# A change to a kernel

A Trainium2 kernel in raw Bass. Each change is traced through the code before it is run; then its result is given, and at the end why.

## The inputs

From the reference program:

~~~python
D_MODEL = 1024
BATCH = 1
SEQ = 256
DEPTH = 2
HEAD_DIM = 64
NSA_HEADS = 8
NSA_KV_HEADS = 2
NSA_GROUP = NSA_HEADS // NSA_KV_HEADS
NSA_WIDTH = NSA_HEADS * HEAD_DIM
KV_WIDTH = NSA_KV_HEADS * HEAD_DIM
CMP_LEN = 32
CMP_STRIDE = 16
CMP_HIDDEN = 2 * HEAD_DIM
SEL_BLOCK = 64
N_SELECT = 16
WINDOW = 512
Q_BLOCK = 128
MASK_VALUE = -1e30
SEL_FORCE = 1e6
CONV_WIDTH = 256
CONV_K = 3
HGRN_HEADS = 4
HGRN_WIDTH = HGRN_HEADS * HEAD_DIM
HGRN_CHUNK = 64
LB_FLOOR = 1e-30
MIX_WIDTH = NSA_WIDTH + CONV_WIDTH + HGRN_WIDTH
ROPE_THETA = 10000.0
MEM_LEN = 256
CROSS_HEADS = 4
CROSS_WIDTH = CROSS_HEADS * HEAD_DIM
N_GROUPS = 4
EXPERTS_PER_GROUP = 8
N_EXPERTS = N_GROUPS * EXPERTS_PER_GROUP
EXPERT_TOP_K = 2
D_EXPERT = 512
RMS_EPS = 1e-6
IN_SIZES = (NSA_WIDTH, KV_WIDTH, KV_WIDTH, KV_WIDTH, KV_WIDTH, KV_WIDTH, KV_WIDTH, NSA_HEADS * 3,
            CONV_WIDTH, CONV_WIDTH, CONV_WIDTH, HGRN_WIDTH, HGRN_WIDTH, HGRN_WIDTH, HGRN_WIDTH)
IN_WIDTH = sum(IN_SIZES)
def setup_inputs(seed: int = 0) -> dict:
    key = jax.random.key(seed)
    ks = jax.random.split(key, 24)
    f32 = jnp.float32
    def nrm(k, shape, scale):
        return jax.random.normal(k, shape, f32) * scale
    def gain(k, shape):
        return 1.0 + 0.1 * jax.random.normal(k, shape, f32)
    D = D_MODEL
    return {
        'x': nrm(ks[0], (BATCH, SEQ, D), 1.0),
        'mem': nrm(ks[1], (BATCH, MEM_LEN, D), 1.0),
        'w_in': nrm(ks[2], (DEPTH, D, IN_WIDTH), D ** -0.5),
        'conv_w': nrm(ks[3], (DEPTH, CONV_K, CONV_WIDTH), CONV_K ** -0.5),
        'cmp_pe': nrm(ks[4], (DEPTH, 2, CMP_LEN, HEAD_DIM), 0.02),
        'cmp_w1': nrm(ks[5], (DEPTH, 2, CMP_LEN * HEAD_DIM, CMP_HIDDEN), (CMP_LEN * HEAD_DIM) ** -0.5),
        'cmp_w2': nrm(ks[6], (DEPTH, 2, CMP_HIDDEN, HEAD_DIM), CMP_HIDDEN ** -0.5),
        'hgrn_lb_logits': nrm(ks[7], (DEPTH, HGRN_WIDTH), 1.0),
        'hgrn_norm': gain(ks[8], (DEPTH, HGRN_WIDTH)),
        'w_out': nrm(ks[9], (DEPTH, MIX_WIDTH, D), MIX_WIDTH ** -0.5),
        'cross_wq': nrm(ks[10], (DEPTH, D, CROSS_WIDTH), D ** -0.5),
        'cross_wkv': nrm(ks[11], (DEPTH, D, 2 * CROSS_WIDTH), D ** -0.5),
        'cross_wo': nrm(ks[12], (DEPTH, CROSS_WIDTH, D), CROSS_WIDTH ** -0.5),
        'router_group_w': nrm(ks[13], (DEPTH, D, N_GROUPS), D ** -0.5),
        'router_group_b': nrm(ks[14], (DEPTH, N_GROUPS), 0.01),
        'router_expert_w': nrm(ks[15], (DEPTH, D, N_EXPERTS), D ** -0.5),
        'router_expert_b': nrm(ks[16], (DEPTH, N_EXPERTS), 0.01),
        'expert_w_gate_up': nrm(ks[17], (DEPTH, N_EXPERTS, D, 2 * D_EXPERT), D ** -0.5),
        'expert_w_down': nrm(ks[18], (DEPTH, N_EXPERTS, D_EXPERT, D), D_EXPERT ** -0.5),
        'norm_mix': gain(ks[19], (DEPTH, D)),
        'norm_cross': gain(ks[20], (DEPTH, D)),
        'norm_mem': gain(ks[21], (DEPTH, D)),
        'norm_ffn': gain(ks[22], (DEPTH, D)),
        'norm_final': gain(ks[23], (D,)),
    }
def setup_inputs(seed=0):
    import zlib
    import numpy as np
    out = dict(_drawn_inputs(seed))
    spreads = {}
    factors = {'cmp_pe': 2.998, 'router_group_b': 4.522}
    for name, (base, spread) in spreads.items():
        noise = np.random.default_rng([zlib.crc32(name.encode()), seed]).standard_normal(out[name].shape)
        drawn = base * np.exp(spread * noise) if base else spread * noise
        out[name] = jnp.asarray(drawn.astype(out[name].dtype))
    for name, factor in factors.items():
        out[name] = (out[name] * factor).astype(out[name].dtype)
    return out
~~~

## The kernel

This version passes the check below. Parts that the changes do not touch are left out, as marked.

~~~python
from contextlib import ExitStack
import concourse.bass as bass
from concourse import mybir
F32 = mybir.dt.float32
BF16 = mybir.dt.bfloat16
U8 = mybir.dt.uint8
I32 = mybir.dt.int32
ALU = mybir.AluOpType
ACT = mybir.ActivationFunctionType
AX = mybir.AxisListType.X
P = 128
D = 1024
EPS = 1e-6
LB_FLOOR = 1e-30
HD = 64
KV = 2
GRP = 4
# ... lines 18 to 25 left out
GROUPS = [(br, tt, i, n) for tt, heads in enumerate((((0, 4),), ((0, 2), (2, 2)))) for br in ("sel", "win")
          for i, n in heads]
NN = len(GROUPS)
GROUPS += [("cross", tt, 0, 2) for tt in range(2)]
NG = len(GROUPS)
USES = {
    0: ["xT1", "dg_0", "lv1_0", "lv2_0", "lv4_0", "lv8_0", "cc", "lv16_0", "lv32_0", "ch", "lv64_0", "off_0",
        "wo0", "wo2", "yT0", "cq0", "yT2", "co0", "co2", "zT2"],
    1: ["xT2", "dg_1", "lv1_1", "lv2_1", "lv4_1", "cb", "lv8_1", "lv16_1", "hg", "lv32_1", "lv64_1", "off_1", "hi",
        "wo1", "wo3", "yT1", "yT3", "cq1", "co1", "co3", "zT3", "pos"],
    2: ["xT3", "rsrow", "cmph", "vwgl", "cmp_s_0"] + [f"s{n}_0" for n in range(NN)] + ["av"]
       + [f"s{n}_0" for n in range(NN, NG)],
    3: ["xT0", "hf", "ksvs", "cmpo", "cmp_s_1"] + [f"s{n}_1" for n in range(NG)],
    4: ["hq", "hidT", "rk", "cmp_t"] + [f"t{n}_0" for n in range(NG)] + ["zT0"],
    5: ["ckv", "rq0"] + [f"t{n}_1" for n in range(NN)] + ["hot"] + [f"t{n}_1" for n in range(NN, NG)] + ["zT1"],
    6: ["q0", "rq1", "o6", "xo0", "rt"],
# ... lines 42 to 48 stand in the diff
LAST_USE = ["memk", "hq", "ksvs", "q1", "cmph", "cmpo", "cc", "hi", "hg", "wo2", "wo3", "co3"]
N_SETUP = 2
MEM_BANKS = [0, 4, 5, 6]
# ... lines 52 to 57 left out
def hymba(nc, L, x, mem, w_units, w_gu, w_dn, norm_final,
          params, lb_logits, consts, masks, out):
    T = 256
    DEPTH = L
    E = w_gu.shape[1]
    PAIRS = E // 2
# ... lines 64 to 66 left out
    with ctx:
# ... lines 68 to 75 left out
        xhat = sb("xhat", [P, 2, 1024])
# ... lines 77 to 80 left out
        par = sb("par", [P, DEPTH, NPAR])
        lb_in = sb("lb_in", [P, DEPTH, 2])
        lbf = sb("lbf", [P, DEPTH, 2])
        oml = sb("oml", [P, DEPTH, 2])
        small = sb("small", [P, 254])
        posv = sb("posv", [P, 2, PAIRS, BLOCKS])
        gates = sb("gates", [P, 2, PAIRS, BLOCKS])
        order_i = sb("order_i", [1, E], I32)
        npass_i = sb("npass_i", [1, 2], I32)
# ... lines 90 to 112 left out
        G_MIX, G_CROSS, G_MEM, G_FFN, CONVW, PE_C, HNORM, RBIAS, RW = 0, 8, 16, 24, 32, 38, 70, 72, 108
# ... lines 114 to 153 left out
        def probs(n):
            if n < NN:
                return probs_b if n % 2 else probs_a
            return flatx[:, 0:1024] if n % 2 else rest[:, 1024:2048]
        def pT_of(n):
            return pT if n < NN else flatx[:, 1024:2048]
# ... lines 160 to 162 left out
        gate = sb("gate", [P, 2, 24])
        cvw = sb("cvw", [P, 6])
        (ssq, rs, hsum, hrs, lbt, cmx, csum, crr) = cut(small[:, 0:92], [2, 2, 8, 8, 24, 16, 16, 16])
# ... lines 166 to 171 stand in the diff
            rest[:, :], [8 * ROWS, 1024, 768, 768, 384, 2 * ROWS, 2 * ROWS, 256])
        xg = xg_b.rearrange("p (k s) -> p k s", k=8)
        pm = pm_b.rearrange("p (t e s) -> p t e s", t=2, e=BLOCKS)
# ... lines 175 to 193 left out
        gain_row = memT[:, :, :].rearrange("p k t -> p (k t)")[:, 0:D]
# ... lines 195 to 200 left out
        efilled_of = [[sem(f"ebank{b}_filled_{l}") for b in range(8)] for l in range(DEPTH)]
        edrained_of = [[sem(f"ebank{b}_drained_{l}") for b in range(8)] for l in range(DEPTH)]
        dloaded = [sem(f"dense{s}_loaded") for s in range(3)]
        eloaded_of = [[sem(f"expert{s}_loaded_{l}") for s in range(6)] for l in range(DEPTH)]
        odd_loaded_of = [[sem(f"odd_expert{s}_loaded_{l}") for s in range(3)] for l in range(DEPTH)]
        vloaded = sem("memory_value_weights_loaded")
        small_read_of = [sem(f"smaller_first_rows_read_{l}") for l in range(DEPTH)]
        half_read_of = [sem(f"gate_up_first_rows_read_{l}") for l in range(DEPTH)]
        events = {}
        def ev(name):
            of = name[0:2] if name in LEVELS_Q or name in LEVELS_K else name
            if of not in events:
                events[of] = sem(of)
            return events[of]
# ... lines 215 to 227 left out
        s_out = sem("out_stored")
        dve_step, pool_step, setup_step = sem("dve_step"), sem("pool_step"), sem("setup_step")
        stepped_of = [sem(f"ranks_stepped_{l}") for l in range(DEPTH)]
        onehot_of = [sem(f"onehot_ready_{l}") for l in range(DEPTH)]
        pg_of = [sem(f"gated_onehot_ready_{l}") for l in range(DEPTH)]
# ... lines 233 to 236 left out
            def link(self, ins):
                self.n += 1
                ins.then_inc(self.sem, 1)
                self.eng.wait_ge(self.sem, self.base + self.n)
                if self.apart:
                    alone(self.eng)
            def close(self):
                assert self.n == self.steps, (str(self.sem), self.n, self.steps)
        def alone(eng):
            eng.nop(nofuse=True)
# ... lines 247 to 279 left out
        def _(sp):
# ... lines 281 to 287 left out
            for l in range(DEPTH):
# ... lines 289 to 304 left out
                sp.wait_ge(ev("h_mix"), l + 1)
# ... lines 306 to 310 left out
                alone(sp)
# ... lines 312 to 314 left out
                alone(sp)
# ... lines 316 to 319 left out
                alone(sp)
                load_of(2, 2, True)
                sp.wait_ge(ev("npass_ready"), l + 1)
                alone(sp)
                npass = sp.value_load(npass_i[0:1, 0:1], min_val=1, max_val=MAXP)
                def first_rows(t, odd, it):
                    sp.wait_ge(small_read, it)
                    alone(sp)
                    load_expert((t + 1) % PAIRS, 1, not odd)
                    sp.wait_ge(half_read, it)
                    alone(sp)
                    load_expert((t + 1) % PAIRS, 0, not odd)
                def other_rows(t, odd, it):
                    sp.wait_ge(efilled[2], it)
                    alone(sp)
                    load_expert(t % PAIRS, 3, odd)
                def down(t, odd, it):
                    sp.wait_ge(efilled[4], it * 2 - 1)
                    alone(sp)
                    load_expert(t % PAIRS, 5, odd)
                    sp.wait_ge(efilled[5], it * 2 - 1)
                    alone(sp)
                    load_expert(t % PAIRS, 4, odd)
                for t in range(1, 1 + STEPS_AHEAD):
# ... lines 344 to 347 left out
                    alone(sp)
# ... lines 349 to 352 left out
                with sp.Fori(STEPS_AHEAD // 2, npass * (PAIRS // 2) - 1) as i:
                    for step in (1, 2):
# ... lines 355 to 359 left out
                        alone(sp)
# ... lines 361 to 364 left out
                down(PAIRS - 1, True, it)
                sp.wait_ge(efilled[3], it + 1)
# ... lines 367 to 375 stand in the diff
                return pe.matmul(out_ap, lhsT=lhsT, rhs=rhs, start=start, stop=stop, skip_group_check=True)
            pe.wait_ge(s_ident, 16)
# ... lines 378 to 384 left out
            n_pairs = None
            for l in range(DEPTH):
                efilled, edrained = efilled_of[l], edrained_of[l]
                half_read, small_read = half_read_of[l], small_read_of[l]
                onehot_ready, pg_ready = onehot_of[l], pg_of[l]
                def wait(name):
                    pe.wait_ge(ev(name), nth(name, l))
                def settled(*uses):
                    for use in {PLACE[use][0]: use for use in sorted(uses, key=lambda u: PLACE[u][1])}.values():
# ... lines 394 to 414 left out
                def turn(prefix, stage, tt, rows=xhat):
                    wait(f"xhat{tt}_{stage}" if rows is xhat else f"h{tt}_{stage}")
                    for j in range(2):
                        bk = bank_free(pe, l, f"{prefix}T{tt * 2 + j}")
                        for d in range(4):
                            k = 4 * j + d
                            ins = pe.transpose(bk[:, d * P:(d + 1) * P], rows[:, tt, k * P:(k + 1) * P], ident)
                        bank_done(ins, f"{prefix}T{tt * 2 + j}")
                if l:
                    for b in (0, 1):
                        pe.wait_ge(edrained_of[l - 1][b], n_pairs + 2)
                    for b in (2, 3):
                        pe.wait_ge(edrained_of[l - 1][b], n_pairs * 2 + 1)
                    pe.wait_ge(edrained_of[l - 1][7], n_pairs * 2 + 1)
# ... lines 429 to 433 left out
                for c in range(2):
                    u = unit_view(0, 8, 256)
                    ins = project_T(bk[:, c * 256:(c + 1) * 256], lambda k: u[:, k, c * P:(c + 1) * P],
# ... lines 437 to 443 stand in the diff
                    for b in (4, 5):
                        pe.wait_ge(edrained_of[l - 1][b], n_pairs * 3 + 1)
                    pe.wait_ge(edrained_of[l - 1][6], n_pairs * 2 + 1)
                settled("xT0", "xT1", "xT2", "xT3")
                unit_loaded(pe, l, 1)
                u = unit_view(1, 8, 512)
                two_T("hf", u, C_HF - C_HQ, xnT)
# ... lines 451 to 453 left out
                bk = bank_free(pe, l, "rsrow")
                for tt in range(2):
                    ins = mm(bk[:, tt * P:(tt + 1) * P], ones, mem_diag[:, tt * P:(tt + 1) * P], True, True)
                bank_done(ins, "rsrow")
# ... lines 458 to 495 left out
                bk = bank_free(pe, l, "ksvs")
                key_T(bk, u, C_KS - C_KC)
                bank_done(columns_N(bk, u, C_KS - C_KC + P, P, 256), "ksvs")
# ... lines 499 to 545 left out
                def scores(n):
                    bks = [bank_free(pe, l, f"s{n}_{v}") for v in range(2)]
                    br, tt, i0, nh = GROUPS[n]
# ... lines 549 to 566 left out
                def turn_probs(n):
                    pe.wait_ge(ev("p_scaled"), l * NG + (n + 1))
# ... lines 569 to 574 left out
                def values(n):
                    wait_drained(pe, l, f"t{n}_0")
                    wait_drained(pe, l, f"t{n}_1")
                    br, tt, i0, nh = GROUPS[n]
# ... lines 579 to 666 left out
                bk = bank_free(pe, l, "av")
# ... lines 668 to 672 left out
                bank_done(ins, "av")
# ... lines 674 to 687 left out
                bank_free(pe, l, "wo0")
                out_proj("wo0", 0, 6, 7, mixT, 0, w_mix(0))
# ... lines 690 to 698 left out
                bank_free(pe, l, "wo1")
                out_proj("wo1", 0, 6, 7, mixT, 0, w_mix(1))
                settled("hot")
                out_proj("wo0", 6, 8, 7, mixT, 0, w_mix(0))
                out_proj("wo1", 6, 8, 7, mixT, 0, w_mix(1))
# ... lines 704 to 718 left out
                def cross_out(tt):
                    settled(f"xo{tt}")
                    for n in range(2):
                        use = f"co{2 * tt + n}"
# ... lines 723 to 740 stand in the diff
                scores(NN + 1)
                bank_free(pe, l, "xo0")
                values(NN)
                cross_out(0)
                turn_probs(NN + 1)
                bank_free(pe, l, "xo1")
                values(NN + 1)
                turn("z", "ffn", 0, h)
# ... lines 749 to 757 left out
                turn("z", "ffn", 1, h)
                bank_done(route(1), "rt")
                wait("chosen")
                bk = bank_free(pe, l, "pos")
# ... lines 762 to 766 left out
                bank_done(ins, "pos")
                for b in range(8):
                    wait_drained(pe, l, USES[b][-1])
                def gather(n, b):
# ... lines 771 to 773 left out
                    for d in range(4 * b, 4 * b + 4):
                        for tt in range(2):
                            ins = mm(banks[d // 4][:, (d % 4) * ROWS:(d % 4 + 1) * ROWS], xhat[:, tt, d * P:(d + 1) * P],
# ... lines 777 to 784 left out
                alone(pe)
                npass = pe.value_load(npass_i[0:1, 0:1], min_val=1, max_val=MAXP)
                def pair(t, odd, slot_of):
# ... lines 788 to 822 left out
                    alone(pe)
# ... lines 824 to 858 left out
                n_pairs = npass * PAIRS
        @block.scalar
        def _(act):
            def copy(out_ap, in_ap, scale=1.0):
                return act.activation(out_ap, in_ap, ACT.Copy, scale=scale)
# ... lines 864 to 868 left out
            n_pairs = None
            for l in range(DEPTH):
                efilled, edrained = efilled_of[l], edrained_of[l]
                def wait(name):
                    act.wait_ge(ev(name), nth(name, l))
                def drain(use, pairs):
                    bk = bank_full(act, l, use)
                    for out_ap, part, scale in pairs:
                        ins = copy(out_ap, part(bk), scale)
# ... lines 878 to 892 stand in the diff
                    for d in range(4):
                        ins = act.activation(xnT[:, 4 + d, tt * P:(tt + 1) * P], bk[:, d * P:(d + 1) * P],
                                             ACT.Identity, scale=pcol(l, gain + 4 + d, 1))
                    bank_drained(ins, f"{prefix}T{2 * tt + 1}")
# ... lines 897 to 900 left out
                act.activation(scratch[:, 33:34], ident[:, 0:1], ACT.Exp)
                if l:
                    for b in (6, 7):
# ... lines 904 to 914 stand in the diff
                    for j in range(1, 4):
                        keep_mem(j)
                    act.wait_ge(s_mem, 16)
                    for tt in range(2):
                        ins = act.activation(mem_sq[:, tt, :], mem_raw[:, tt, :], ACT.Square,
                                             accum_out=mem_ssq[:, tt:tt + 1])
# ... lines 921 to 923 left out
                bk = bank_full(act, l, "hf")
                bank_drained(act.activation(f_b, whole(bk), ACT.Exp, scale=-1.0), "hf")
                bank_drained(drain("hq", [(q_b, whole, HD ** -0.5)]), "hq")
                bank_drained(drain("ksvs", [(kraw[:, 0, :], lambda b: b[:, 0:256], 1.0),
                                            (vv[:, 0:256], lambda b: b[:, 256:512], 1.0)]), "ksvs")
                bank_drained(drain("q0", [(qraw_b[:, 0:512], whole, 1.0)]), "q0")
                bank_drained(drain("q1", [(qraw_b[:, 512:1024], whole, 1.0)]), "q1")
                bk = bank_full(act, l, "cmph")
                act.activation(cmp_e, bk[:, 0:P], ACT.Exp, scale=-1.0).then_inc(ev("cmp_e"), 1)
# ... lines 933 to 939 left out
                bk = bank_full(act, l, "vwgl")
                b3 = bk[:, 0:304].rearrange("p (t c) -> p t c", t=2)
                copy(v_of["win"], b3[:, :, 0:P])
                bank_drained(act.activation(gate[:, :, :], b3[:, :, P:152], ACT.Exp, scale=-1.0), "vwgl")
                def exps(n):
                    nh = GROUPS[n][3]
                    nk = 512 // nh
                    act.wait_ge(ev("max_ready"), l * NG + (n + 1))
                    for v in range(2):
                        bk = banks[PLACE[f"s{n}_{v}"][0]]
                        for j in range(nh):
# ... lines 951 to 957 stand in the diff
                    bank_drained(drain(f"t{n}_0", [(pT_of(n)[:, 0:512], whole, 1.0)]), f"t{n}_0")
                wait("cmp_shifted")
                act.activation(cmpP, cmpP, ACT.Exp,
                               scale=HD ** -0.5).then_inc(ev("cmp_exp"), 1)
# ... lines 962 to 970 left out
                act.activation(hgs_b, whole(bk), ACT.Exp, scale=-1.0)
# ... lines 972 to 986 left out
                bk = bank_full(act, l, "av")
                act.activation(kt0_b, whole(bk), ACT.Square).then_inc(ev("o_squares"), 1)
# ... lines 989 to 991 left out
                for c in range(2):
                    ins = act.activation(mixT[:, 6 + c, :], bk[:, c * 256:(c + 1) * 256], ACT.Identity,
                                         scale=pcol(l, HNORM + c, 1))
                bank_drained(ins, "hot")
                def keep_queries(tt):
# ... lines 997 to 1010 stand in the diff
                exps(NN + 1)
                keep_pT(NN + 1)
                bank_drained(drain("xo1", [(coT[:, :, P:256], lambda b: two(b[:, 0:256]), 1.0)]), "xo1")
                norm("ffn", 0)
                turned("z", G_FFN, 0)
                norm("ffn", 1)
                turned("z", G_FFN, 1)
                for tt in range(2):
                    wait(f"rstd{tt}_ffn")
                    act.activation(xhat[:, tt, :], h[:, tt, :], ACT.Identity,
                                   scale=rs[:, tt:tt + 1]).then_inc(ev(f"xhat{tt}_ffn"), 1)
# ... lines 1022 to 1024 left out
                alone(act)
                npass = act.value_load(npass_i[0:1, 0:1], min_val=1, max_val=MAXP)
                with act.Fori(0, npass * PAIRS) as t:
# ... lines 1028 to 1036 left out
                    act.wait_ge(efilled[5], it * 2 + 1)
                    for q in (0, 2):
                        ins = act.activation(ys[2 * SLOTS:3 * SLOTS, q * 256:(q + 1) * 256],
# ... lines 1040 to 1051 stand in the diff
                for l in range(DEPTH):
                    pool.memset(scratch[:, b + 12 * l:b + 12 * l + 1], 0.0).then_inc(edrained_of[l][b], 1)
            for n, b in enumerate((1, 2, 3, 7)):
                pool.memset(scratch[:, 8 + n:9 + n], 0.0).then_inc(drained[b], 1)
# ... lines 1056 to 1059 left out
            for l in range(DEPTH):
                chain = Chain(pool, pool_step, l * POOL_STEPS, POOL_STEPS, apart=True)
                def wait(name):
                    pool.wait_ge(ev(name), nth(name, l))
                    alone(pool)
                def tt_(out_ap, a, c, op):
                    return pool.tensor_tensor(out_ap, a, c, op)
                wait("h_mix")
# ... lines 1068 to 1074 left out
                if l:
                    wait("xhat1_mix")
# ... lines 1077 to 1092 left out
                for L in HALVES[1:] + [128]:
                    i = (HALVES + [128]).index(L)
                    if i >= 3:
                        bank_full(pool, l, f"lv{L // 4}_1")
# ... lines 1097 to 1108 left out
                    if L == 8:
                        wait_drained(pool, l, "ksvs")
# ... lines 1111 to 1128 left out
                if l + 1 < DEPTH:
                    pool.wait_ge(pg_of[l], 2)
                    alone(pool)
                    gained(xnT[:, :, :], l + 1).then_inc(ev("memG"), 1)
        @block.vector
        def _(dve):
            V = dve
            MUL, ADD, SUB, MAX, MIN, EQ, GT, LT = (ALU.mult, ALU.add, ALU.subtract, ALU.max, ALU.min, ALU.is_equal,
                                                   ALU.is_gt, ALU.is_lt)
            setup = Chain(dve, setup_step, 0, None)
            def bc(ap, *shape):
                return ap.broadcast_to([P, *shape])
# ... lines 1141 to 1152 stand in the diff
                return ins
            dve.wait_ge(s_par, 16)
            for j in range(4):
# ... lines 1156 to 1159 left out
            def set_up():
                dve.wait_ge(ev("mem_squares"), 1)
                setup.link(inverse_root(setup.link, mem_rs, mem_ssq, 1.0 / D))
# ... lines 1163 to 1168 left out
                setup.link(V.tensor_reduce(mx, lb_in[:, :, :].rearrange("p l c -> p c l"), AX, MAX))
                V.tensor_tensor(lbf[:, :, :], lb_in[:, :, :], bc(mx.unsqueeze(1), DEPTH, 2), SUB).then_inc(ev("lb_in"), 1)
                dve.wait_ge(ev("lb_exp"), 1)
                setup.link(V.tensor_reduce(tot_, oml[:, :, :].rearrange("p l c -> p c l"), AX, ADD))
                setup.link(V.reciprocal(tot_, tot_))
                setup.link(V.tensor_tensor(oml[:, :, :], oml[:, :, :], bc(tot_.unsqueeze(1), DEPTH, 2), MUL))
                setup.link(V.tensor_copy(lbf[:, 0, :], oml[:, 0, :]))
                for j in range(1, DEPTH):
                    setup.link(V.tensor_tensor(lbf[:, j, :], lbf[:, j - 1, :], oml[:, j, :], ADD))
                setup.link(V.tensor_copy(run, oml[:, 0, :]))
                setup.link(V.tensor_tensor(lbf[:, :, :], lbf[:, :, :], bc(run.unsqueeze(1), DEPTH, 2), SUB))
                setup.link(V.tensor_scalar(oml[:, :, :], lbf[:, :, :], -1.0, 1.0, MUL, ADD))
                setup.link(V.tensor_scalar(lbf[:, :, :], lbf[:, :, :], LB_FLOOR, None, MAX))
                dve.wait_ge(ev("masks"), 2)
                V.memset(scratch[:, 24:25], 0.0).then_inc(ev("setup_done"), 1)
            for l in range(DEPTH):
                efilled, edrained = efilled_of[l], edrained_of[l]
                onehot_ready, pg_ready, stepped = onehot_of[l], pg_of[l], stepped_of[l]
                chain = Chain(dve, dve_step, l * DVE_STEPS, DVE_STEPS)
                link = chain.link
                def wait(name):
                    dve.wait_ge(ev(name), nth(name, l))
                def own(name, ins):
                    ins.then_inc(ev(name), 1)
                    wait(name)
# ... lines 1194 to 1202 stand in the diff
                    bank_drained(V.tensor_tensor(xnT[:, 0:4, tt * P:(tt + 1) * P],
                                                 bk[:, 0:512].rearrange("p (d t) -> p d t", d=4), g, MUL),
                                 f"{prefix}T{2 * tt}")
                def add_out(prefix, stage, tt):
                    for n in range(2):
# ... lines 1208 to 1210 left out
                        bank_drained(V.tensor_tensor(hh, hh, bk[:, 0:512], ADD), use)
                    for n in range(2):
                        wait_drained(dve, l, f"{prefix}{tt * 2 + n}")
                    done(f"h{tt}_{stage}", 28 + tt)
# ... lines 1215 to 1223 stand in the diff
                    set_up()
                for tt in range(2):
                    ins = V.tensor_scalar(mem_diag[:, tt * P:(tt + 1) * P], ident, mem_rs[:, tt:tt + 1], None, MUL)
                ins.then_inc(ev("mem_diag"), 1)
                wait_drained(dve, l, "hf")
                link(V.tensor_scalar(tmp, f_b, 1e37, 1.0, MIN, ADD))
                link(V.reciprocal(tmp, tmp))
                link(V.scalar_tensor_tensor(k_b, f_b, 1e37, tmp, MIN, MUL))
                for c in range(2):
                    ins = V.tensor_scalar(f_[:, c, :], two(tmp)[:, c, :], oml[:, l, c:c + 1], lbf[:, l, c:c + 1],
                                          MUL, ADD)
                own("f_ready", ins)
# ... lines 1236 to 1238 left out
                bk = bank_full(dve, l, "rsrow")
                bank_drained(V.tensor_copy(mem_diag, bk[:, 0:256]), "rsrow")
                wait_drained(dve, l, "rsrow")
                bk = bank_full(dve, l, "memk")
                bank_drained(V.tensor_tensor(memk, two(bk[:, 0:512]), bc(mem_diag.unsqueeze(1), 2, 256), MUL), "memk")
                def level_q(L):
                    i = (HALVES + [128]).index(L)
                    own(f"qt{L}", V.tensor_tensor(qt_b[i % 2], q_b, f_b, MUL))
# ... lines 1247 to 1252 left out
                def level_mask(name, m):
                    for half in range(2):
# ... lines 1255 to 1258 left out
                        alone(dve)
# ... lines 1260 to 1262 left out
                def rotate(use, rot, name, last):
# ... lines 1264 to 1268 left out
                    ins = V.tensor_tensor(rot, rot, tmp, ADD)
# ... lines 1270 to 1273 left out
                def maxima(n):
                    nh = GROUPS[n][3]
                    for v in range(2):
                        bk = bank_full(dve, l, f"s{n}_{v}")
# ... lines 1278 to 1284 stand in the diff
                    for v in range(2):
                        wait_drained(dve, l, f"s{n}_{v}")
                    r = att_rr[n % 2][:, 0:2 * nh]
                    link(V.reciprocal(r, att_sum[n % 2][:, 0:2 * nh]))
                    if br != "cross":
                        gv = gate[:, tt, :].rearrange("p (v i b) -> p v i b", v=KV, i=GRP)
                        r2 = r.rearrange("p (v i) -> p v i", v=KV)
                        link(V.tensor_tensor(r2, r2, gv[:, :, i0:i0 + nh, 1 if br == "sel" else 2], MUL))
                    pp = probs(n).rearrange("p (h k) -> p h k", h=2 * nh)
                    V.tensor_tensor(pp, pp, bc(r.unsqueeze(2), 2 * nh, 512 // nh), MUL).then_inc(ev("p_scaled"), 1)
                def keep_pT(n):
                    bk = bank_full(dve, l, f"t{n}_1")
                    bank_drained(V.tensor_copy(pT_of(n)[:, 512:1024], bk[:, 0:512]), f"t{n}_1")
# ... lines 1298 to 1301 left out
                for s in range(2):
                    for a in (0, 8):
                        pe_ = pcol(l, PE_C + s * 16 + a, 8).unsqueeze(1).unsqueeze(3)
                        ins = V.tensor_tensor(
                            xe[:, s * 2:s * 2 + 2, a:a + 8, 0:15],
                            b3[:, s * 2:s * 2 + 2, a:a + 120].rearrange("p g (c a) -> p g a c", a=8),
                            bc(pe_, 2, 8, 15), ADD)
# ... lines 1309 to 1312 left out
                bk = bank_full(dve, l, "cmph")
                wait("cmp_e")
                link(V.tensor_scalar(cmp_e, cmp_e, 1.0, None, ADD))
                link(V.reciprocal(cmp_e, cmp_e))
                own("cmp_hid", V.tensor_tensor(cmp_x, cmp_e, bk[:, 0:P], MUL))
                bank_drained(V.memset(scratch[:, 26:27], 0.0), "cmph")
# ... lines 1319 to 1324 left out
                wait_drained(dve, l, "vwgl")
                gf = flat(gate[:, :, :])
                link(V.tensor_scalar(gf, gf, 1.0, None, ADD))
                link(V.reciprocal(gf, gf))
                bk = bank_full(dve, l, "cmpo")
                V.tensor_copy(kc[:, :], bk[:, 0:NCMP])
                bank_drained(V.tensor_tensor(
                    vblk.rearrange("p i (v d) -> p i v d", v=KV),
                    bc(bk[:, 64:64 + P].rearrange("p (v d) -> p v d", v=KV).unsqueeze(1), GRP, KV, HD),
                    bc(own_block.unsqueeze(3), GRP, KV, HD), MUL), "cmpo")
# ... lines 1335 to 1355 left out
                link(V.tensor_reduce(csum, cp, AX, ADD))
# ... lines 1357 to 1386 left out
                link(V.tensor_scalar(hgs_b, hgs_b, 1.0, None, ADD))
# ... lines 1388 to 1394 left out
                link(V.tensor_reduce(hsum, kt0_b.rearrange("p (g e) -> p g e", e=HD), AX, ADD))
                link(inverse_root(link, hrs, hsum, 1.0 / HD))
                bk = bank_full(dve, l, "av")
                o_ = kt1_b.rearrange("p (g e) -> p g e", e=HD)
                bank_drained(V.tensor_tensor(o_, bk[:, 0:512].rearrange("p (g e) -> p g e", e=HD),
                                             bc(hrs.unsqueeze(2), 8, HD), MUL), "av")
                wait_drained(dve, l, "av")
# ... lines 1402 to 1404 left out
                bank_drained(V.tensor_copy(mixT[:, 2:4, P:256], two(bk[:, 0:512])[:, :, P:256]), "o7")
                add_out("wo", "cross", 0)
# ... lines 1407 to 1415 stand in the diff
                bk = bank_full(dve, l, "xo0")
                bank_drained(V.tensor_copy(coT[:, :, 0:P], two(bk[:, 0:256])), "xo0")
                normalise(NN + 1)
                add_out("co", "ffn", 0)
                keep_pT(NN + 1)
                turned("z", G_FFN, 0)
                norm("ffn", 0)
                add_out("co", "ffn", 1)
                turned("z", G_FFN, 1)
                norm("ffn", 1)
# ... lines 1426 to 1428 left out
                for tt in range(2):
                    ins = V.scalar_tensor_tensor(rl[:, tt, :], bk[:, tt * 36:(tt + 1) * 36], rs[:, tt:tt + 1],
                                                 pcol(l, RBIAS, 36), MUL, ADD)
# ... lines 1432 to 1440 left out
                link(V.tensor_scalar(r_in.rearrange("p t (g e) -> p t g e", g=4), bc(r_g1.unsqueeze(3), 2, 4, 8),
                                     1e30, -1e30, MUL, ADD))
                link(V.tensor_tensor(le, le, r_in, ADD))
                link(V.tensor_reduce(r_e1, le, AX, MAX))
                first_of_max(r_e1, le, iota_e, 32, r_o1)
                link(V.scalar_tensor_tensor(r_in, r_o1, -1e30, le, MUL, ADD))
                link(V.tensor_reduce(r_e2, r_in, AX, MAX))
                first_of_max(r_e2, r_in, iota_e, 32, r_o2)
                V.tensor_tensor(chosen_b[:, :, :], r_o1, r_o2, ADD).then_inc(ev("chosen"), 1)
# ... lines 1450 to 1452 left out
                link(V.tensor_reduce(r_sg, rexp[:, :, 0:4], AX, ADD))
                link(V.scalar_tensor_tensor(r_t, rexp[:, :, 4], 1.0, r_sg, ADD, MUL))
# ... lines 1455 to 1458 left out
                link(V.tensor_tensor(r_gate, r_o1, r_o2, ADD))
# ... lines 1460 to 1477 left out
                bank_drained(V.tensor_copy(r_cnt, bk[:, 2 * E:3 * E]), "pos")
# ... lines 1479 to 1481 left out
                wait_drained(dve, l, "pos")
# ... lines 1483 to 1494 left out
                link(V.tensor_scalar(r_steps, iota_slot[:, 0:MAXP], float(SLOTS), r_top, MUL, LT))
                link(V.tensor_reduce(r_np, r_steps, AX, ADD))
                own("npass_ready", V.tensor_copy(npass_i[0:1, 0:1], r_np[0:1, :]))
# ... lines 1498 to 1504 left out
                link(V.tensor_scalar(r_pos, r_pos, -1.0, None, ADD))
# ... lines 1506 to 1509 left out
                V.tensor_scalar(posv[:, :, :, 2], posv[:, :, :, 0], -float(SLOTS), None, ADD)
# ... lines 1511 to 1513 left out
                alone(dve)
                npass = dve.value_load(npass_i[0:1, 0:1], min_val=1, max_val=MAXP)
                with dve.Fori(0, npass * PAIRS) as t:
# ... lines 1517 to 1539 left out
                    for tt in range(2):
                        for n in range(2):
                            b = (6 if tt == 0 else 4) + n
                            dve.wait_ge(efilled[b], it * 2 + 2)
                            hh = h[:, tt, n * 512:(n + 1) * 512]
                            V.tensor_tensor(hh, hh, banks[b][:, 0:512], ADD).then_inc(edrained[b], 1)
                    for b in (4, 5):
# ... lines 1547 to 1562 stand in the diff
    half = HD // 2
    inv = (10000.0 ** (-np.arange(half, dtype=np.float32) / half)).astype(np.float32)
    ang = (np.arange(256, dtype=np.float32)[None, :] * inv[p % half][:, None]).astype(np.float32)
# ... lines 1566 to 1571 left out
    own = np.zeros((P, GRP, KV), np.float32)
    own[p, rows // KV, rows % KV] = 1.0
    f = np.concatenate([
# ... lines 1575 to 1578 left out
        ok.reshape(P, 32), own.reshape(P, 8),
# ... lines 1580 to 1586 left out
def kernel(**inputs):
# ... lines 1588 to 1592 left out
    L = a["w_in"].shape[0]
# ... lines 1594 to 1604 left out
    w_q = a["w_in"][:, :, 0:512].reshape(L, D, KV, GRP, HD).transpose(0, 1, 3, 2, 4).reshape(L, D, 512)
    heads = a["w_out"][:, 0:512].reshape(L, KV, GRP, HD, D).transpose(0, 2, 1, 3, 4).reshape(L, 512, D)
# ... lines 1607 to 1642 left out
~~~

## The check

Each version is built for the chip and then run in the instruction-level simulator with its race detector on. The run must end, and the outputs must be finite and agree with the reference within bounds. A version can fail by a data race, a semaphore race, a deadlock, NaN or inf, wrong values, a read of memory that it has not written, or a refusal by the build. The simulator fills memory that was never written with NaN and refuses most reads of bytes that still belong to an earlier tile.

## Change 1, to the kernel above

~~~diff
--- before.py
+++ after.py
@@ -42,7 +42,7 @@
     7: ["memk", "q1", "kw", "o7", "memv", "xo1"],
 }
 PLACE = {name: (b, n) for b, names in USES.items() for n, name in enumerate(names)}
-DVE_STEPS, POOL_STEPS = 162, 23
+DVE_STEPS, POOL_STEPS = 150, 23
 N_UNITS = 12
 W2_AT = 8 * (C_CB - C_KW)
 UNIT_COLS = [2048, 4096, 4096, 4096, 4096, W2_AT + 128, 4096, 4096, 2048, 4096, 4096, 4096]
@@ -166,6 +166,7 @@
         att_mx, att_nb, att_sum, att_rr = [
             [small[:, 190 + 16 * n + 8 * b:198 + 16 * n + 8 * b] for b in range(2)] for n in range(4)]
         scratch = small[:, 136:172]
+        rs_neg, rs_pos = small[:, 96:98], small[:, 98:100]
         mem_rs, mem_ssq = small[:, 92:94], small[:, 94:96]
         root_x, root_t = small[:, 172:180], small[:, 180:188]
         (xg_b, ys_b, sgate, hid, ht_b, pm_b, pg_b, pgt_b) = cut(
@@ -367,9 +368,11 @@
                 alone(sp)
             sp.wait_ge(ev("memG_ring"), DEPTH - 1)
             sp.dma_start(gain_row, norm_final.partition_broadcast(P)).then_inc(s_gain, 16)
-            sp.wait_ge(ev("out_ready"), 1)
-            sp.dma_start(out.rearrange("(t p) d -> p t d", p=P), xhat[:, :, :]).then_inc(s_out, 16)
-            sp.wait_ge(s_out, 16)
+            for tt in range(2):
+                sp.wait_ge(ev("out_ready"), tt + 1)
+                alone(sp)
+                sp.dma_start(out[tt * P:(tt + 1) * P, :], xhat[:, tt, :]).then_inc(s_out, 16)
+            sp.wait_ge(s_out, 32)
         @block.tensor
         def _(pe):
             def mm(out_ap, lhsT, rhs, start, stop):
@@ -437,7 +440,7 @@
                                     xnT if l else memG_ring)
                     if c == 1:
                         bank_done(ins, "memk")
-                    if c == l:
+                    if c == 0:
                         turn("x", "mix", 0)
                         turn("x", "mix", 1)
                 if l:
@@ -723,18 +726,18 @@
                         bank_free(pe, l, use)
                         out_proj(use, 0, 2, 1, coT, tt, lambda k: wo_v[:, k, n * 512:(n + 1) * 512])
                 wo_v = dense[:, 2, 2048:4096].rearrange("p (k c) -> p k c", k=2)
-                turn("y", "cross", 0)
+                turn("y", "cross", 0, h)
                 pe.wait_ge(vloaded, l * 16 + 16)
                 if l:
                     pe.wait_ge(ev("memG_ring"), l)
                 bank_free(pe, l, "memv")
                 memory_values(0)
                 unit_loaded(pe, l, 11)
+                turn("y", "cross", 1, h)
                 cross_query(0)
                 bank_done(memory_values(1), "memv")
                 settled("cq0")
                 scores(NN)
-                turn("y", "cross", 1)
                 cross_query(1)
                 turn_probs(NN)
                 settled("cq1", "memv")
@@ -878,15 +881,9 @@
                     return ins
                 def squares(stage, tt):
                     return act.activation(xhat[:, tt, :], h[:, tt, :], ACT.Square, accum_out=ssq[:, tt:tt + 1])
-                def scale(stage):
-                    act.activation(xhat[:, 0, :], h[:, 0, :], ACT.Identity,
-                                   scale=rs[:, 0:1]).then_inc(ev("xhat0_" + stage), 1)
                 def norm(stage, tt):
                     wait(f"h{tt}_{stage}")
                     squares(stage, tt).then_inc(ev(f"squares{tt}_{stage}"), 1)
-                    if tt == 0 and stage != "ffn":
-                        wait("rstd0_" + stage)
-                        scale(stage)
                 def turned(prefix, gain, tt):
                     bk = bank_full(act, l, f"{prefix}T{2 * tt + 1}")
                     alone(act)
@@ -904,11 +901,14 @@
                         act.wait_ge(edrained_of[l - 1][b], n_pairs * 2 + 1)
                 if l == 0:
                     act.wait_ge(s_x, 16)
-                squares("mix", 0)
-                wait("h_mix")
-                squares("mix", 1).then_inc(ev("squares_mix"), 1)
-                wait("rstd_mix")
-                scale("mix")
+                squares("mix", 0).then_inc(ev("squares0_mix"), 1)
+                if l:
+                    for b in (4, 5):
+                        act.wait_ge(edrained_of[l - 1][b], n_pairs * 3 + 1)
+                squares("mix", 1).then_inc(ev("squares1_mix"), 1)
+                wait("rstd1_mix")
+                act.activation(xhat[:, 1, :], h[:, 1, :], ACT.Identity,
+                               scale=rs[:, 1:2]).then_inc(ev("xhat1_mix"), 1)
                 turned("x", G_MIX, 0)
                 turned("x", G_MIX, 1)
                 if l == 0:
@@ -951,7 +951,8 @@
                             at = v * 512 + j * nk
                             s = v * nh + j
                             ins = act.activation(probs(n)[:, at:at + nk], bk[:, j * nk:(j + 1) * nk], ACT.Exp,
-                                                 bias=att_nb[n % 2][:, s:s + 1], scale=HD ** -0.5,
+                                                 bias=att_nb[n % 2][:, s:s + 1],
+                                                 scale=HD ** -0.5 if n < NN else rs_pos[:, n - NN:n - NN + 1],
                                                  accum_out=att_sum[n % 2][:, s:s + 1])
                         bank_drained(ins, f"s{n}_{v}")
                 def keep_pT(n):
@@ -997,14 +998,14 @@
                     bank_drained(drain(f"cq{tt}", [(cq[:, :, tt * P:(tt + 1) * P], lambda b: two(b[:, 0:256]), 1.0)]),
                                  f"cq{tt}")
                 norm("cross", 0)
+                turned("y", G_CROSS, 0)
                 norm("cross", 1)
-                turned("y", G_CROSS, 0)
+                turned("y", G_CROSS, 1)
                 keep_queries(0)
                 bk = bank_full(act, l, "memv")
                 for tt in range(2):
                     ins = copy(memv[:, tt, :], bk[:, tt * 256:(tt + 1) * 256], mem_rs[:, tt:tt + 1])
                 bank_drained(ins, "memv")
-                turned("y", G_CROSS, 1)
                 exps(NN)
                 keep_queries(1)
                 keep_pT(NN)
@@ -1040,12 +1041,11 @@
                                              banks[5][q * SLOTS:(q + 1) * SLOTS, 0:256], ACT.Copy)
                     ins.then_inc(edrained[5], 1)
                 n_pairs = npass * PAIRS
-            act.wait_ge(ev("h_mix"), DEPTH + 1)
-            for tt in range(2):
-                ins = act.activation(xhat[:, tt, :], h[:, tt, :], ACT.Square, accum_out=ssq[:, tt:tt + 1])
-            ins.then_inc(ev("squares_final"), 1)
-            act.wait_ge(ev("rstd_final"), 1)
-            act.activation(xhat[:, 0, :], h[:, 0, :], ACT.Identity, scale=rs[:, 0:1]).then_inc(ev("xhat0_final"), 1)
+            for tt, uses, n in ((0, (6, 7), 2), (1, (4, 5), 3)):
+                for b in uses:
+                    act.wait_ge(edrained_of[DEPTH - 1][b], n_pairs * n + 1)
+                act.activation(xhat[:, tt, :], h[:, tt, :], ACT.Square,
+                               accum_out=ssq[:, tt:tt + 1]).then_inc(ev(f"squares{tt}_final"), 1)
         @block.gpsimd
         def _(pool):
             for b in range(8):
@@ -1141,12 +1141,15 @@
             def inverse_root(link, y, squares, scale):
                 n = y.shape[1]
                 x, t = root_x[:, 0:n], root_t[:, 0:n]
-                link(V.tensor_scalar(x, squares, scale, EPS, MUL, ADD))
-                link(V.tensor_scalar(t.bitcast(I32), x.bitcast(I32), 1, None, ALU.logical_shift_right))
-                link(V.tensor_scalar(y.bitcast(I32), t.bitcast(I32), -1.0, float(0x5F3759DF), MUL, ADD))
+                V.tensor_scalar(x, squares, -0.5 * scale, -0.5 * EPS, MUL, ADD)
+                link(V.tensor_scalar(t, squares, scale, EPS, MUL, ADD))
+                link(V.tensor_scalar(y.bitcast(I32), t.bitcast(I32), -0.5, float(0x5F3759DF), MUL, ADD))
                 for step in range(3):
-                    link(V.tensor_tensor(t, y, y, MUL))
-                    link(V.scalar_tensor_tensor(t, t, -0.5, x, MUL, MUL))
+                    if n == 1:
+                        link(V.scalar_tensor_tensor(t, y, x, y, MUL, MUL))
+                    else:
+                        link(V.tensor_tensor(t, y, y, MUL))
+                        link(V.tensor_tensor(t, t, x, MUL))
                     ins = V.scalar_tensor_tensor(y, t, 1.5, y, ADD, MUL)
                     if step < 2:
                         link(ins)
@@ -1194,9 +1197,9 @@
                 def norm(stage, tt):
                     wait(f"squares{tt}_{stage}")
                     own(f"rstd{tt}_{stage}", inverse_root(link, rs[:, tt:tt + 1], ssq[:, tt:tt + 1], 1.0 / D))
-                    if tt == 1 and stage != "ffn":
-                        V.tensor_scalar(xhat[:, 1, :], h[:, 1, :], rs[:, 1:2], None,
-                                        MUL).then_inc(ev("xhat1_" + stage), 1)
+                    if stage == "cross":
+                        V.tensor_scalar(rs_neg[:, tt:tt + 1], rs[:, tt:tt + 1], -HD ** -0.5, None, MUL)
+                        link(V.tensor_scalar(rs_pos[:, tt:tt + 1], rs[:, tt:tt + 1], HD ** -0.5, None, MUL))
                 def turned(prefix, gain, tt):
                     bk = bank_full(dve, l, f"{prefix}T{2 * tt}")
                     g = bc(pcol(l, gain, 4).unsqueeze(2), 4, P)
@@ -1215,9 +1218,9 @@
                 def done(name, col):
                     V.memset(scratch[:, col:col + 1], 0.0).then_inc(ev(name), 1)
                 done("h_mix", 25)
-                wait("squares_mix")
-                own("rstd_mix", inverse_root(link, rs, ssq, 1.0 / D))
-                V.tensor_scalar(xhat[:, 1, :], h[:, 1, :], rs[:, 1:2], None, MUL).then_inc(ev("xhat1_mix"), 1)
+                norm("mix", 0)
+                V.tensor_scalar(xhat[:, 0, :], h[:, 0, :], rs[:, 0:1], None, MUL).then_inc(ev("xhat0_mix"), 1)
+                norm("mix", 1)
                 turned("x", G_MIX, 0)
                 turned("x", G_MIX, 1)
                 if l == 0:
@@ -1278,7 +1281,8 @@
                         ins = V.tensor_reduce(att_mx[n % 2][:, v * nh:(v + 1) * nh],
                                               bk[:, 0:512].rearrange("p (h k) -> p h k", h=nh), AX, MAX)
                     link(ins)
-                    V.tensor_scalar(att_nb[n % 2][:, 0:2 * nh], att_mx[n % 2][:, 0:2 * nh], -HD ** -0.5, None,
+                    V.tensor_scalar(att_nb[n % 2][:, 0:2 * nh], att_mx[n % 2][:, 0:2 * nh],
+                                    -HD ** -0.5 if n < NN else rs_neg[:, n - NN:n - NN + 1], None,
                                     MUL).then_inc(ev("max_ready"), 1)
                 def normalise(n):
                     br, tt, i0, nh = GROUPS[n]
@@ -1407,9 +1411,9 @@
                 norm("cross", 0)
                 add_out("wo", "cross", 1)
                 turned("y", G_CROSS, 0)
+                turned("y", G_CROSS, 1)
                 norm("cross", 1)
                 maxima(NN)
-                turned("y", G_CROSS, 1)
                 normalise(NN)
                 keep_pT(NN)
                 maxima(NN + 1)
@@ -1547,16 +1551,12 @@
                         dve.wait_ge(edrained[b], it * 3 + 4)
                     for b in (6, 7):
                         dve.wait_ge(edrained[b], it * 2 + 3)
-            V.memset(scratch[:, 31:32], 0.0).then_inc(ev("h_mix"), 1)
             dve.wait_ge(s_gain, 16)
-            dve.wait_ge(ev("squares_final"), 1)
-            inverse_root(setup.link, rs, ssq, 1.0 / D).then_inc(ev("rstd_final"), 1)
-            dve.wait_ge(ev("rstd_final"), 1)
-            setup.link(V.tensor_scalar(xhat[:, 1, :], h[:, 1, :], rs[:, 1:2], None, MUL))
-            V.tensor_tensor(xhat[:, 1, :], xhat[:, 1, :], gain_row, MUL)
-            dve.wait_ge(ev("xhat0_final"), 1)
-            setup.link(V.tensor_tensor(xhat[:, 0, :], xhat[:, 0, :], gain_row, MUL))
-            V.memset(scratch[:, 32:33], 0.0).then_inc(ev("out_ready"), 1)
+            for tt in range(2):
+                dve.wait_ge(ev(f"squares{tt}_final"), 1)
+                setup.link(inverse_root(setup.link, rs[:, tt:tt + 1], ssq[:, tt:tt + 1], 1.0 / D))
+                V.scalar_tensor_tensor(xhat[:, tt, :], h[:, tt, :], rs[:, tt:tt + 1], gain_row, MUL,
+                                       MUL).then_inc(ev("out_ready"), 1)
 def constants():
     import numpy as np
     p = np.arange(P)
~~~

### Trace

1. The diff, in order.
 - `DVE_STEPS` goes from 162 to 150.
 - `rs_neg, rs_pos` are new views of `small[:, 96:100]`.
 - SP stores the output in two halves on `out_ready` 1 and 2, and ends on `s_out` 32.
 - PE `memk` loop: `if c == l` becomes `if c == 0`, which moves the xT transposes (banks 0 to 3) relative to the reads of `xnT`.
 - PE cross: `turn("y", "cross", tt, h)` transposes raw `h`, and tt=1 runs earlier.
 - ACT: `scale` is removed, `squares{tt}_mix` is split, ACT writes `xhat[:, 1]`, and there are new waits on `edrained` 4 and 5.
 - ACT `exps`: the scale becomes `rs_pos` for cross. The order of `turned("y", ...)` changes, and the final squares are split.
 - DVE: `inverse_root` is rewritten, `norm` makes `rs_neg`/`rs_pos`, the mix stage is reordered, `maxima` uses `rs_neg`, the cross order changes, and the final norm is fused.

2. Chain count. The old `inverse_root` linked 3, plus 2 per step over three steps, plus 2, which is 11. Old per-layer calls: one for mix, one for `hrs`, two cross and two ffn, so 6 × 11 = 66. The new one links 2 + 3 + 2 = 7 for n == 1 and 2 + 6 + 2 = 10 for n = 8. New total: mix 14, `hrs` 10, cross 2 × (7 + 1) = 16, ffn 14, which is 54. The drop is 12, and 162 − 12 = 150. The assertion in `close` holds. `setup` has steps `None`.

3. `inverse_root` values. x = −0.5(scale·sq + EPS) and t = scale·sq + EPS. The seed is −0.5·bits(t) + 0x5F3759DF. The integer passes through fp32, so the seed is off by some tens of low bits, which is harmless before three Newton steps. Each step gives y(1.5 − 0.5·v·y²), as before. The x write is unlinked, but the following t instruction is linked on the same engine, and the Trainium skill's VectorE page treats the semaphore as what makes a read-after-write safe. VectorE is strict FIFO, so t's completion is taken after x's. `own("f_ready", ins)` relies on the same shape for two writes. The seed line reads only t, and x is first read after two linked waits.

4. Does the cross softmax keep its value when the queries come from raw `h`? The gain is still applied in `turned`, and the missing factor is rs per token. For groups NN and NN+1 the partition is the token of tile tt, and `n - NN` is 0 or 1. The exponent is rs/8·s − rs/8·max with rs positive, which equals the old one. `rs_neg` and `rs_pos` are written in `norm("cross", tt)` before `maxima(NN + tt)`; the `rs_pos` link waits, and `max_ready` carries both to ACT. A `[P,1]` fp32 pointer is legal as a scale on ACT and as a scalar on DVE. Values agree.

5. Does the `h` transpose race with a writer of `h`? `turn` waits on `h{tt}_cross`, incremented by `done` after both wo halves are drained. The next write of `h` is `add_out("co", "ffn", tt)`, which needs a co bank that PE fills later in program order. Closed by that PE order.

6. Mix on ACT, l = 1. `squares("mix", 0)` follows the waits on 6 and 7 at 2·n_pairs + 1. `squares("mix", 1)` follows 4 and 5 at 3·n_pairs + 1. DVE's own loop waits `it * 3 + 4` and `it * 2 + 3`, the same totals for it = n_pairs − 1. So `h` is complete for each half. DVE then writes `xhat[:, 0]` after `squares0_mix`. ACT writes `xhat[:, 1]` after `rstd1_mix`, which follows its own square. At l = 0 ACT waits `s_x` 16; the load lines are left out.

7. The PE hunk `if c == 0`. Layer 0: the projection operand is `memG_ring` (`xnT if l else memG_ring`), c = 0 projects, the transposes go out, and c = 1 projects from `memG_ring` again. For l = 0, `c == l` and `c == 0` are the same test, so nothing changes.
 Layer 1: the operand is `xnT`. Pool filled it with `gained(xnT[:, :, :], l + 1).then_inc(ev("memG"), 1)` in layer 0, so it holds the memory rows. Old order: c = 0 reads `xnT`, c = 1 reads `xnT`, then `turn("x", "mix", 0)` and `(…, 1)`. New order: c = 0 reads `xnT`, both turns run, then c = 1 reads `xnT`.

8. Who writes `xnT` after the turns? DVE's `turned("x", G_MIX, 0)` does `bank_full(dve, l, "xT0")` and then writes `xnT[:, 0:4, tt * P:(tt + 1) * P]`. ACT does `bank_full(act, l, "xT1")`, `alone(act)` and then writes `xnT[:, 4 + d, tt * P:(tt + 1) * P]`. The fills they wait for are `bank_done(ins, "xT0")` to `"xT3"` on transposes that PE now issues before the c = 1 matmuls.
 Could an earlier wait hold these writers until the c = 1 reads end? On DVE the printed lines before `turned("x", ...)` are `done("h_mix", 25)`, `norm("mix", 0)`, the `xhat0_mix` write and `norm("mix", 1)`. `bank_full(dve, l, "memk")` comes only after the hf and rsrow work. On ACT the waits are `edrained`, `rstd1_mix` and the xT fill. None is met by an increment from c = 1, whose only marker is `bank_done(ins, "memk")`.

9. The c = 1 group in time. `ident` and `rows` feed xT0, xT1, xT2 and xT3, four transposes each. DVE may start on the xT0 bank while PE is still in xT1 to xT3. The c = 1 projection then reads `xnT[:, k, 0:256]` for k = 0 to 7, while DVE and ACT overwrite k 0 to 3 and 4 to 7 for tokens 0 to 127 and then 128 to 255. `settled("xT0", ...)` stands after the loop and orders only hf and later reads. The writes and the c = 1 reads are unordered both ways. Where the writes come first, the second half of the memory keys is built from x instead of memory. The reads of c = 0 remain safe, since they precede the transposes on PE.

10. Remaining places.
 - Cross `turned` tt=1 on ACT and DVE writes the other token half of `xnT` from that which `cross_query(0)` works on, judging by its `cq0` drain to `tt * P`.
 - `probs(NN + 1)` and `pT_of(NN)` are written only after later PE fills, which follow both y turns.
 - The final stage: ACT squares into `xhat[:, tt]`, and DVE overwrites it after `squares{tt}_final`. SP's two stores read separate rows after `out_ready` 1 and 2, both from in-order DVE. `s_out` 32 is awaited only at the full total.

11. Weighing. The arithmetic, the step count and the new semaphore values close. The layer-1 order of the `memk` projection does not: PE reads `xnT` for c = 1 after releasing the fills that let DVE and ACT overwrite it, and no wait stands between. This holds on every schedule. The race detector should meet it first, ahead of the wrong values that would follow. The forecast is a data race on `xnT` in layer 1.

Verdict before the run: it fails with a data race (chance of passing: 4 in 100).

### Result

The version deadlocked.

~~~text
DeadlockException: Deadlock detected!
simulate(): machine quiescent with 33 timeline(s) still parked — deadlock:
  core 0 I-2543: parked on SemWait { wait: SyncWait { sync_type: semaphore, id: 108, ant_name: Some("bank0_drained"), wait_mode: sem_ge_imm, wait_value: Some(17), wait_reg: None }, receive_overhead_ns: 29 }
  core 0 I-4713: parked on SemWait { wait: SyncWait { sync_type: semaphore, id: 101, ant_name: Some("bank1_filled"), wait_mode: sem_ge_imm, wait_value: Some(17), wait_reg: None }, receive_overhead_ns: 4 }
  core 0 I-5190: parked on SemWait { wait: SyncWait { sync_type: semaphore, id: 190, ant_name: Some("gated_onehot_ready_0"), wait_mode: sem_ge_imm, wait_value: Some(2), wait_reg: None }, receive_overhead_ns: 8 }
  core 0 I-5766: parked on SemWait { wait: SyncWait { sync_type: semaphore, id: 100, ant_name: Some("bank0_filled"), wait_mode: sem_ge_imm, wait_value: Some(17), wait_reg: None }, receive_overhead_ns: 7 }
[cut]
~~~

## Trying a fix

The cut message shows four waits, here matched to engines by the code. DVE and ACT want `bank0_filled` and `bank1_filled` at 17: in layer 0 the seventeenth uses of those banks are `yT2` and `yT3`. PE wants `bank0_drained` at 17, likely sixteen uses plus one set-up drain. The sixteenth is `cq0`, but `turn("y", "cross", 1, h)`, moved ahead of `cross_query(0)`, asks for `yT2` before `cq0` is filled. PE waits for a drain whose fill stands behind it; Pool's 2 on `gated_onehot_ready_0` only follows. `USES[0]` has to list `yT2` before `cq0`. Moving the turn back would undo the change, and ACT also turns tile 1 before `keep_queries(0)`. Bank 1 already has `yT3` before `cq1`. The separate `memk` race of step 9 needs `c == l` again.

~~~diff
--- before.py
+++ after.py
@@ -31,5 +31,5 @@
 USES = {
     0: ["xT1", "dg_0", "lv1_0", "lv2_0", "lv4_0", "lv8_0", "cc", "lv16_0", "lv32_0", "ch", "lv64_0", "off_0",
-        "wo0", "wo2", "yT0", "cq0", "yT2", "co0", "co2", "zT2"],
+        "wo0", "wo2", "yT0", "yT2", "cq0", "co0", "co2", "zT2"],
     1: ["xT2", "dg_1", "lv1_1", "lv2_1", "lv4_1", "cb", "lv8_1", "lv16_1", "hg", "lv32_1", "lv64_1", "off_1", "hi",
         "wo1", "wo3", "yT1", "yT3", "cq1", "co1", "co3", "zT3", "pos"],
@@ -441,5 +441,5 @@
                     if c == 1:
                         bank_done(ins, "memk")
-                    if c == 0:
+                    if c == l:
                         turn("x", "mix", 0)
                         turn("x", "mix", 1)
~~~

`yT2` now needs only the drain of `yT0`, and `cq0` follows the drain of `yT2`, in the order of PE, DVE and ACT. The number of uses of bank 0 stays 20, so later counts hold. In layer 1 both `memk` projections read `xnT` before the transposes release its writers. What remains is a left-out helper with a fixed order, or an overlap of `small[:, 96:100]` in left-out lines; neither is indicated by a printed line. Chance of passing: 83 in 100.

The patched version passed the check.

The run confirms that the cycle on bank 0 is gone; the patched version was not run on a chip. The patch cures the fault and keeps the early second cross turn. "would undo the change" is too broad: moving the turn back would take back that part only. Hunk 2 gives up the changed `memk` test; no run tested it alone, so the race of step 9 is not proven. The set-up drain was a guess at left-out lines. The bodies of `bank_free`, `bank_full` and `cross_query` are left out too, so the bank waits were matched to uses by their names, the printed call order and the values in the message.

## Why change 1 failed

The code's own rule decides this. `PLACE` numbers each use of a bank by its position in `USES`, so PE must use a bank in that order. In the earlier kernel `cross_query(0)` stood before the second cross turn, which matched the list.

A chip would hang too: the Trainium skill's page on debugging hangs names unsatisfiable semaphore waits as a cause (not run).

The trace in hindsight. Step 10 missed the fault. It looked at the second cross turn only for overwrites of `xnT`, and step 1 rightly listed that move but not its banks. No step checked that PE could issue `turn("y", "cross", 1, h)` at the new place. Setting the printed `"yT0", "cq0", "yT2"` beside the new PE order would have shown the mismatch.

Step 11 called the race certain on every schedule and first to be met. That is false, because layer 0 stops before layer 1's `memk` projection. Its statement that the semaphore values close overlooked the wait on `bank0_drained`. Steps 7 to 9 still find a missing order between the c = 1 reads of `xnT` and the writes in `turned("x", ...)`. No run shows that second fault. The patched version does not have it, because hunk 2 restores `if c == l`.

The counts in step 2 (66 to 54 links, 162 to 150) and the drain totals in step 6 recount correctly.

To carry over. When a change reorders PSUM-producing calls on PE and bank waits are numbered from a fixed use list, write out each touched bank's new issue order beside that list. A use issued before one listed ahead of it waits for a drain that cannot come.
